# A change to a kernel

A Trainium2 kernel in raw Bass. Each change is traced through the code before it is run; then its result is given, and at the end why.

## The inputs

From the reference program:

~~~python
D_MODEL = 1024
BATCH = 1
SEQ = 1024
DEPTH = 1
DEC_BATCH = 8
DEC_SEQ = 4
PAST_LEN = 8192
PAGE_SIZE = 128
HEAD_DIM = 64
N_HEADS = 8
D_ATTN = N_HEADS * HEAD_DIM
D_CONV = D_MODEL - D_ATTN
CONV_WIDTH = 3
WINDOWS = (128, 512, 2048)
DILATIONS = (1, 4, 16)
MAX_WINDOW = max(WINDOWS)
Q_BLOCK = 128
D_IN = 3 * D_ATTN + 3 * D_CONV
D_FF = -(-8 * D_MODEL // (3 * 256)) * 256
RMS_EPS = 1e-6
ATTN_SCALE = HEAD_DIM ** -0.5
NEG_INF = -1e30
kernel_name = "hymba_longnet_shortconv_step"
_drawn_inputs = setup_inputs
def setup_inputs(seed: int = 0) -> dict:
    key = jax.random.key(seed)
    ks = jax.random.split(key, 16)
    f32 = jnp.float32
    n_buf = min(MAX_WINDOW, PAST_LEN)
    def nrm(k, shape, scale):
        return jax.random.normal(k, shape, f32) * scale
    return {
        'x_prompt': nrm(ks[0], (BATCH, SEQ, D_MODEL), 1.0),
        'x_sample': nrm(ks[1], (DEC_BATCH, DEC_SEQ, D_MODEL), 1.0),
        'state_attn_k': nrm(ks[2], (DEPTH, DEC_BATCH, n_buf, N_HEADS, HEAD_DIM), 1.0),
        'state_attn_v': nrm(ks[3], (DEPTH, DEC_BATCH, n_buf, N_HEADS, HEAD_DIM), 1.0),
        'state_conv': nrm(ks[4], (DEPTH, DEC_BATCH, CONV_WIDTH - 1, D_CONV), 1.0),
        'norm_mix_g': 1.0 + nrm(ks[5], (DEPTH, D_MODEL), 0.01),
        'w_in': nrm(ks[6], (DEPTH, D_MODEL, D_IN), D_MODEL ** -0.5),
        'w_conv': nrm(ks[7], (DEPTH, CONV_WIDTH, D_CONV), CONV_WIDTH ** -0.5),
        'w_out': nrm(ks[8], (DEPTH, D_ATTN + D_CONV, D_MODEL), (D_ATTN + D_CONV) ** -0.5),
        'norm_ffn_g': 1.0 + nrm(ks[9], (DEPTH, D_MODEL), 0.01),
        'w_gate': nrm(ks[10], (DEPTH, D_MODEL, D_FF), D_MODEL ** -0.5),
        'w_up': nrm(ks[11], (DEPTH, D_MODEL, D_FF), D_MODEL ** -0.5),
        'w_down': nrm(ks[12], (DEPTH, D_FF, D_MODEL), D_FF ** -0.5),
        'norm_final_g': 1.0 + nrm(ks[13], (D_MODEL,), 0.01),
    }
def setup_inputs(seed=0):
    import zlib
    import numpy as np
    out = dict(_drawn_inputs(seed))
    spreads = {}
    factors = {'norm_mix_g': 3.827,
     'norm_ffn_g': 39.864,
     'norm_final_g': 30.028,
     'state_attn_k': 2.942,
     'state_attn_v': 3.572}
    for name, (base, spread) in spreads.items():
        noise = np.random.default_rng([zlib.crc32(name.encode()), seed]).standard_normal(out[name].shape)
        drawn = base * np.exp(spread * noise) if base else spread * noise
        out[name] = __import__('jax').numpy.asarray(drawn.astype(out[name].dtype))
    for name, factor in factors.items():
        out[name] = (out[name] * factor).astype(out[name].dtype)
    return out
~~~

## The kernel

This version passes the check below. Parts that the changes do not touch are left out, as marked.

~~~python
from contextlib import ExitStack
import numpy as np
import concourse.bass as bass
from concourse import mybir
F32 = mybir.dt.float32
F32R = mybir.dt.float32r
I32 = mybir.dt.int32
I16 = mybir.dt.int16
ALU = mybir.AluOpType
ACT = mybir.ActivationFunctionType
AX = mybir.AxisListType
P = 128
D = 1024
KT = D // P
# ... lines 15 to 17 left out
TOK = PROMPT + SAMP
# ... lines 19 to 23 left out
FF = 2816
# ... lines 25 to 27 left out
FT = FF // P
HK = FT // 2
# ... lines 30 to 42 left out
STAGE = 2
SLOTS = 2 * RING
RAWS = 4
PAIR_FIRST, PAIR_END = 6, 20
PAIRS = list(range(PAIR_FIRST, PAIR_END, 2))
# ... lines 48 to 54 left out
def build(nc, xT, w, gains, taps, conv_state, state_k, state_v, yT, kT, v_out, conv_tail):
    with ExitStack() as ctx:
# ... lines 57 to 63 left out
        res = resid[:, :].rearrange("p (k t) -> p k t", k=KT)
# ... lines 65 to 81 left out
        w_stage = sb("w_stage", [P, STAGE, 1024])
        w_hi = sb("w_hi", [P, RING, 1024], F32R)
        w_lo = sb("w_lo", [P, RING, 1024], F32R)
        with ExitStack() as ffn:
# ... lines 86 to 94 left out
            raw2 = over("raw2", [P, 1024])
            t_buf = over("t_buf", [P, 2, 512])
        with nc.sbuf_tensor("v_buf", [P, 2, 2048], F32) as v_buf:
            pass
        pt_hi = sb("pt_hi", [P, KT, 256], F32R)
        pt_lo = sb("pt_lo", [P, KT, 256], F32R)
        out32 = sb("out32", [P, 4, CH])
        s_turn = sb("s_turn", [P, 8, P])
        work = sb("work", [P, 4244])
        age_i = sb("age_i", [P, 1024], I16)
        taps_sb = sb("taps_sb", [P, 4, 3])
        cst_sb = sb("cst_sb", [P, 4, NB, 2])
        tail_sb = sb("tail_sb", [P, 4, 18])
        gate_cell = sb("gate_cell", [P, 2])
        r_col = sb("r_col", [P, VT])
        x_own = pair_lo[:, 1, 0:2 * SAMP * KT].rearrange("p (k t) -> p k t", k=KT)
        row_neg, row_sum, row_rec = (sb(n, [P, 8]) for n in ("row_neg", "row_sum", "row_rec"))
        k_s = sb("k_s", [P, 4, SAMP])
        v_s = sb("v_s", [SAMP, DA])
        q_blk = sb("q_blk", [P, 4, NB, NT * HEADS])
        row_i, row_f = sb("row_i", [P, 4], I32), sb("row_f", [P, 4])
        slope_i = sb("slope_i", [P, 1], I32)
        slope_n = sb("slope_n", [P, 1])
        key_i, own_i = sb("key_i", [P, KEYS], I16), sb("own_i", [P, 2, SAMP], I16)
        col_i = sb("col_i", [P, 16], I32)
        s_neg, s_sum, s_rec = (sb(n, [P, 2]) for n in ("s_neg", "s_sum", "s_rec"))
        head_mask = sb("head_mask", [P, HEADS, HD])
        head_i = head_mask[:, :, :].bitcast(I32)
        sel_t = sb("sel_t", [P, 16])
        o_s = sb("o_s", [P, 4, SAMP])
        S1, S2, A11, A12 = (tuple(combo[:, x, q, :].rearrange("p (k t) -> p k t", k=4) for x in range(2)) for q in range(4))
        A22, S4 = (tuple(combo_b[:, q, x, :].rearrange("p (k t) -> p k t", k=4) for x in range(2)) for q in range(2))
        A21 = S1
        S3 = tuple(combo_c[:, x, :].rearrange("p (k t) -> p k t", k=4) for x in range(2))
        MOVING = {"P1": A11, "P2": A12, "P3": S4, "P4": A22, "P5": S1, "P6": S2, "P7": S3}
        y11, y12, y21 = (norms[:, i, :, :] for i in range(3))
        s3_f, y22 = (early[:, 1, 2 * x:2 * x + 2, :].rearrange("p k t -> p (k t)").rearrange("p (k t) -> p k t", k=4)
                     for x in range(2))
        wide_h = evac[:, 0:2, :].rearrange("p a t -> p (a t)")[:, 0:6 * P].rearrange("p (i t) -> p i t", i=6)
        late_units = [tuple(combo_c[:, x, 1024 * i:1024 * i + 1024] for x in range(2)) for i in range(2)]
        ssum_o = evac[:, 2:4, :].rearrange("p a t -> p (a t)")
        b1 = [evac[:, i, :].rearrange("p (x t) -> p x t", x=2) for i in range(2)]
        b2, b3 = (evac[:, i, :].rearrange("p (x t) -> p x t", x=2) for i in (2, 3))
        t1, t2 = t_buf[:, 0, :], t_buf[:, 1, :]
        raws = [w_stage[:, 0, :], w_stage[:, 1, :], raw2[:, :], resid[:, 6336:7360]]
        pair_t = [resid[:, 7360 + 256 * i:7616 + 256 * i] for i in (2, 0, 1, 3)]
        norm_row = norms[:, :, :, :].rearrange("p a k t -> p (a k t)")
        hid_row = hid[:, :, :, :].rearrange("p x i t -> p (x i t)")
        tb1, tb2 = norm_row[:, 4160:4672], norm_row[:, 4672:5184]
        b2_even, b3_even = (norm_row[:, 5280 + HT * i:5280 + HT * (i + 1)].rearrange("p (x t) -> p x t", x=2) for i in range(2))
        block_f = [norm_row[:, HT * i:HT * (i + 1)].rearrange("p (k t) -> p k t", k=2) for i in range(3)]
        def second_place(group, i):
            flat = hid_row[:, 2048 + 2 * HT * group:2048 + 2 * HT * (group + 1)] if i == 4 else qk_place[
                :, 2 * HT * (3 * group + i - 1):2 * HT * (3 * group + i)]
            return [flat[:, HT * x:HT * x + HT].rearrange("p (k t) -> p k t", k=2) for x in range(2)]
        second = [{f"s{i}": second_place(group, i) for i in range(1, 5)} for group in range(2)]
        whole = [A12, A22]
        def corner(group, kq, tq):
            return [t[:, 2 * kq:2 * kq + 2, QC * tq:QC * tq + QC] for t in whole[group]]
        def second_moving(group, p):
            plain = {"p1": (0, 0), "p2": (1, 0), "p4": (1, 1)}
            return corner(group, *plain[p]) if p in plain else second[group][{"p5": "s1", "p6": "s2", "p7": "s3", "p3": "s4"}[p]]
        def b2_of(f):
            return b2_even if f in PAIRED and f % 2 == 0 else b2
        def b3_of(f):
            return b3_even if f in PAIRED and f % 2 == 0 else b3
        def weight_t(f):
            return (tb1, tb2) if f in PAIRED and f % 2 else (t1, t2)
        region = {"a": late[:, :, :, :].rearrange("p a k t -> p (a k t)"),
                  "b": early[:, :, :, :].rearrange("p a k t -> p (a k t)"),
                  "c": third[:, :],
                  "e": evac[:, :, :].rearrange("p a t -> p (a t)")}
        exact = {"a": combo[:, :, :, :].rearrange("p x q n -> p (x q n)"),
                 "b": combo_b[:, :, :, :].rearrange("p q x n -> p (q x n)")}
        def place(at, n=1):
            return region[at[0]][:, HT * at[1]:HT * (at[1] + n)]
        hid_hi, hid_lo = (hid[:, x, :, :].rearrange("p i t -> p (i t)") for x in range(2))
        down_raw = [raw2[:, 0:512], raw2[:, 512:1024], t1, t2, w_stage[:, 0, 0:512], w_stage[:, 0, 512:1024],
                    w_stage[:, 1, 0:512], w_stage[:, 1, 512:1024]]
        y_last = place(("a", 4), 4).rearrange("p (k t) -> p k t", k=KT)
        sq_half = [place(("e", 0)), place(("e", 1))]
        sq_part = [region["e"][:, QC * i:QC * i + QC] for i in range(4)]
        ssum_h = [place(("e", 2)), place(("c", 7))]
        wide = [place(at)[:, P * i:P * i + P] for at in (("c", 6), ("b", 15)) for i in range(3)]
        r_in, r_in2 = early[:, 0, 3, :], early[:, 1, 3, :]
        ssum = work[:, TOK:2 * TOK]
        sq = [work[:, 2112:2112 + TOK], work[:, 3168:3168 + TOK]]
        v_hi = [w_hi[:, QK_UNITS % RING, :], pair_hi[:, 0, 0:1024],
                pt_hi[:, 4:8, :].rearrange("p k t -> p (k t)"), pt_hi[:, 0:4, :].rearrange("p k t -> p (k t)")]
        v_lo = [w_lo[:, QK_UNITS % RING, :], pair_lo[:, 0, 0:1024],
                pt_lo[:, 4:8, :].rearrange("p k t -> p (k t)"), pt_lo[:, 0:4, :].rearrange("p k t -> p (k t)")]
        v_low = early[0:SAMP, 0, 1, 0:512]
        h_c, acc_c = work[:, 0:TOK], work[:, TOK:2 * TOK]
        u_c = work[:, 2 * TOK:2 * TOK + 2 + PROMPT + 6 * NB]
        u_s = u_c[:, 2 + PROMPT:].rearrange("p (b t) -> p b t", b=NB)
        count8 = work[:, 3220:4244]
        bias_h = [[work[:, 0:1024], work[:, TOK:TOK + 1024]],
                  [out32[:, :, :].rearrange("p a t -> p (a t)")[:, 0:1024], work[:, 2 * TOK:2 * TOK + 1024]]]
        key_age, key_a, key_b = (work[:, 960 * i:960 * i + 960] for i in range(3))
        key_t, key_n = (work[:, 2880 + 480 * i:3360 + 480 * i].bitcast(I16) for i in range(2))
        k_ring = [resid[:, 4 * ROW * i:4 * ROW * (i + 1)].rearrange("p (j n) -> p j n", j=4) for i in range(2)]
        key_bias = resid[:, 8 * ROW:8 * ROW + KEYS + 2 * SAMP]
        v_ring = [v_buf[:, i, :].rearrange("p (j n) -> p j n", j=4) for i in range(2)] + [
            early[:, x, 1:3, :].rearrange("p k t -> p (k t)")[:, 0:2048].rearrange("p (j n) -> p j n", j=4) for x in range(2)]
        v_pair = [early[:, x, 2, 0:1024].rearrange("p (j n) -> p j n", j=2) for x in range(2)]
        v_room = [tuple(v[:, 2 * x:2 * x + 2, :] for x in range(2)) for v in v_ring] + [tuple(v_pair)]
        s_row = out32[:, :, :].rearrange("p a t -> p (a t)")[:, 0:ROW]
        o_b = resid[:, 0:512]
        def parts(t, at):
            return t[:, at:at + 1024].rearrange("p (x n) -> p x n", x=2)
        late_l = act_lo[:, 4:8, :].rearrange("p k t -> p (k t)")
        st_q = [parts(qk_place, 5376), parts(late_l, 0)]
        st_k = [parts(qk_place, 6400), parts(late_l, 2048)]
        k_second = parts(late_l, 1024)
        q_begin, k_begin = parts(w_hi[:, 0, :], 0), parts(w_lo[:, 0, :], 0)
        st_v = [v.rearrange("p (k e) -> p k e", k=KT) for v in (
            resid[:, 7424:8448], late[:, 1, 4:8, :].rearrange("p k t -> p (k t)")[:, 3072:4096])]
        row_hi, row_lo = ([t[:, 1:3, :].rearrange("p k t -> p (k t)")[:, TOK - CH + CH * i:TOK + CH * i] for i in range(OUT_RING)]
                          for t in (pair_hi, pair_lo))
        late_p = late[:, 0, 4:8, :].rearrange("p k t -> p (k t)")
        p_turn = [[v_buf[:, b, :].rearrange("p (k t) -> p k t", k=KT) for b in range(2)],
                  [late_p[:, 2048 * b:2048 * b + 2048].rearrange("p (k t) -> p k t", k=KT) for b in range(2)]]
        recip = [q_blk[:, t, 0:4, :].rearrange("p b x -> p (b x)") for t in range(4)]
        o_mixed = [s_turn[:, 4 + 2 * b:6 + 2 * b, :].rearrange("p a t -> p (a t)") for b in range(2)]
        def prow(t, h):
            i = t % KT
            n = P * (i + 1)
            if i == 0:
                return out32[:, :, :].rearrange("p a t -> p (a t)")[:, 1024 + P * h:1024 + P * h + P]
            if i == 1:
                return s_turn[:, 2 * h:2 * h + 2, :].rearrange("p a t -> p (a t)")
            base, room = ((3840, 768), (0, 896), (1792, 1024))[(i - 2) % 3]
            return resid[:, base + room * h:base + room * h + n]
        ps = ctx.enter_context(nc.psum_tensor("ps", [P, 8, 512], F32))
        qk_d = nc.dram_tensor("qk_d", [QK_UNITS, 2, P, PROMPT], F32).ap()
        h_d = nc.dram_tensor("h_d", [2, P, FT, HT], F32).ap()
        t_d = nc.dram_tensor("t_d", [HK, P, 2048], F32).ap()
        res_d = nc.dram_tensor("res_d", [P, KT, TOK], F32).ap()
        consts_in, part_in = sem("consts_in"), sem("part_in")
        x_in = [sem(f"x_in{k}") for k in range(KT)]
        w_in = [sem(f"w_in{i}") for i in range(STAGE)]
        rows_stored = [sem(f"rows_stored{i}") for i in range(OUT_RING)]
        k_ld, v_ld = [sem("k_ld0"), sem("k_ld1")], [sem(f"v_ld{i}") for i in range(3)]
        q_first_in, second_in = sem("q_first_in"), sem("second_in")
        k_first_in, v_in = [sem("k_first_in0"), sem("k_first_in1")], [sem("v_in0"), sem("v_in1")]
        row_hi_made, row_lo_made = sem("row_hi_made"), sem("row_lo_made")
        h_out = [[sem(f"h_out{h}{i}") for i in range(2)] for h in range(2)]
        sums_copied, sums_added, scratch_out = sem("sums_copied"), sem("sums_added"), sem("scratch_out")
        part_in_a = {n: [sem(f"{n}_in{i}") for i in range(3)] for n in ("a11", "a12", "a21", "a22")}
        down_in = [sem(f"down_in{i}") for i in range(DOWN_RAWS)]
        y_out = sem("y_out")
        made = sem("made")
        w_split, part_split = sem("w_split"), sem("part_split")
        half_split, dve_split = sem("half_split"), sem("dve_split")
# ... lines 249 to 267 left out
        half_hi, norm_root = sem("half_hi"), sem("norm_root")
# ... lines 269 to 299 left out
        def raw(what, f):
            return raws[RAW_AT[what, f]]
        def raw_ready(eng, what, f):
            eng.wait_ge(raw_in[RAW_AT[what, f]], 16 * RAW_NO[what, f])
        def split_ready(eng, key):
            if key in DVE_LOWS:
                eng.wait_ge(dve_split, DVE_LOWS.index(key) + 1)
            else:
                eng.wait_ge(half_split, LO_NO[key])
        def half_unit(f, product):
            if f == 0:
                return raw("gate" if product == "G" else "up", f)
# ... lines 312 to 314 left out
            g, u = raw("gate", f), raw("up", f)
            first_t, second_t = weight_t(f)
            return {"P1": g[:, 0:512], "P2": g[:, 512:1024], "P6": second_t, "P7": u[:, 0:512], "P5": first_t,
                    "P4": g[:, 512:1024], "P3": u[:, 512:1024]}[product]
        def half_slots(f, product):
            if product in ("A4", "B4"):
# ... lines 321 to 363 left out
        def down_words(s):
            return down_raw[AT[s] % DOWN_RAWS]
# ... lines 366 to 374 left out
        def out_half(product, m):
            n, h = {"P1": (m, 0), "P2": (m, 0), "P6": (m, 1), "P4": (m, 1), "P5": (m + 4, 1), "P7": (m + 4, 1),
                    "P3": (m + 4, 0)}[product]
            return res[:, n, half(h)].rearrange("p (x t) -> p x t", x=2)
# ... lines 379 to 389 left out
        def _(sp):
            def unit(u, slot=None):
# ... lines 392 to 394 left out
                sp.dma_start(w_stage[:, s, :], w[u]).then_inc(w_in[s], 16)
            sp.dma_start(g_sb[:, :, :], gains).then_inc(x_in[0], 16)
            sp.dma_start(res[:, 0, :], xT[:, 0, :]).then_inc(x_in[0], 16)
            sp.dma_start(w_stage[:, 0, 0:256], w[0][:, 0:256]).then_inc(part_in, 16)
            sp.dma_start(res[:, 1, :], xT[:, 1, :]).then_inc(x_in[1], 16)
            sp.dma_start(w_stage[:, 0, 256:1024], w[0][:, 256:1024]).then_inc(w_in[0], 16)
            for k in range(2, KT):
                sp.dma_start(res[:, k, :], xT[:, k, :]).then_inc(x_in[k], 16)
# ... lines 403 to 538 left out
            for product in ("P6", "P4"):
# ... lines 540 to 543 left out
            for k in range(KT):
                sp.dma_start(res[:, k, :], xT[:, k, :]).then_inc(x_in[k], 16)
# ... lines 546 to 548 left out
            def load_raw(what, f):
                at, no = RAW_AT[what, f], RAW_NO[what, f]
                if no == 1 and at < STAGE:
                    sp.wait_ge(w_split, 2 * (FFN0 - STAGE + at) + 2)
                elif no > 1:
                    was, g = RAW_LOADS[at][no - 2]
                    for key in raw_used(was, g):
                        split_ready(sp, key)
                    if was == "gate" and g in PAIRS:
                        sp.wait_ge(pair_sum, pair_sums(g, "second", 3))
                sp.dma_start(raws[at], w[FFN0 + LOAD[what, f]]).then_inc(raw_in[at], 16)
            def store_hidden(h, f):
                sp.wait_ge((hidden1, hidden2)[h], f + 1)
                if f >= 2:
                    sp.wait_ge(h_out[h][f % 2], 16 * (f // 2))
                sp.dma_start(h_d[h, :, f, :].rearrange("p (x t) -> p x t", x=2), b2_of(f) if h else b1[f % 2]
                             ).then_inc(h_out[h][f % 2], 16)
            def put_away(k):
                sp.dma_start(res_d[:, k, :], res[:, k, :]).then_inc(scratch_out, 16)
            def load_hidden(name, piece):
                i, j = int(name[1]) - 1, int(name[2]) - 1
                k, n = 4 * piece, 3 if piece == 2 else 4
                f = HK * j + k
                sp.dma_start(place(HOME[name][k], n).rearrange("p (k t) -> p k t", k=n),
                             h_d[i, :, f:f + n, :]).then_inc(part_in_a[name][piece], 16)
            def load_down(n):
                s = STEP_ORDER[n]
                i, k = divmod(s, HK)
                if n >= DOWN_RAWS:
                    low_ready(sp, STEP_ORDER[n - DOWN_RAWS], 0)
                product = DOWN_PRODUCTS[i]
                if product in W_PLAIN:
                    x, y = W_PLAIN[product]
                    source = w[DOWN0 + HK * x + k][:, 512 * y:512 * y + 512]
                else:
                    source = t_d[k][:, 512 * W_SUMS[product]:512 * W_SUMS[product] + 512]
                sp.dma_start(down_words(s), source).then_inc(down_in[n % DOWN_RAWS], 16)
            for f in range(2):
                load_raw("gate", f)
                load_raw("up", f)
            load_raw("gate", 2)
            store_hidden(0, 0)
            put_away(0)
            put_away(1)
            store_hidden(1, 0)
            put_away(2)
            put_away(3)
            load_raw("up", 2)
            put_away(4)
            put_away(5)
            load_raw("gate", 3)
            store_hidden(1, 1)
            put_away(6)
            put_away(7)
            load_raw("up", 3)
            store_hidden(0, 1)
            load_raw("gate", 4)
            store_hidden(0, 2)
            store_hidden(1, 2)
            load_raw("up", 4)
            load_raw("gate", 5)
            store_hidden(0, 3)
            store_hidden(1, 3)
            load_raw("up", 5)
            sp.wait_ge(scratch_out, 16 * KT)
            load_raw("gate", 6)
            load_raw("up", 6)
            store_hidden(0, 4)
            store_hidden(1, 4)
            load_raw("up", 7)
            load_raw("gate", 7)
            for a in PAIRS:
# ... lines 621 to 628 stand in the diff
                store_hidden(0, a)
                store_hidden(1, a)
            store_hidden(0, PAIR_END - 1)
# ... lines 632 to 639 stand in the diff
            sp.wait_ge(sums_added, 16 * 20)
            split_ready(sp, (FT - 2, "P3"))
# ... lines 642 to 647 stand in the diff
            load_down(2)
            split_ready(sp, (FT - 1, "P6"))
            sp.wait_ge(t_made, T_BASE[FT - 1] + 4)
            load_down(3)
            split_ready(sp, (FT - 1, "P4"))
            load_down(4)
            load_down(5)
            split_ready(sp, (FT - 1, "P3"))
            load_down(6)
            load_down(7)
            load_hidden("a22", 0)
            sp.wait_ge(gate_done, GATE_NO[FT - 1, "P2"])
            load_hidden("a11", 1)
            sp.wait_ge(gate_done, GATE_NO[FT - 1, "P6"])
            load_hidden("a21", 0)
            load_hidden("a22", 1)
            load_hidden("a21", 1)
            sp.wait_ge(gate_done, GATE_NO[FT - 1, "P5"])
            load_hidden("a11", 2)
            load_hidden("a21", 2)
            for s in range(DOWN_RAWS, DOWN_RAWS + 4):
                load_down(s)
            store_hidden(0, FT - 1)
            store_hidden(1, FT - 1)
            sp.wait_ge(h_out[1][1], 16 * HK)
            load_hidden("a22", 2)
            for s in range(DOWN_RAWS + 4, DOWN_RAWS + 10):
                load_down(s)
            sp.wait_ge(h_out[0][1], 16 * HK)
            for piece in range(3):
                load_hidden("a12", piece)
            for s in range(DOWN_RAWS + 10, DOWN_STEPS):
                load_down(s)
            for q in range(3):
                for k in range(KT):
                    sp.wait_ge(last_done, KT * q + k + 1)
                    sp.dma_start(yT[:, q, k, :], res[:, k, quarter(q)]).then_inc(y_out, 16)
            for k, done in ((0, 2), (2, 4), (4, 5)):
                sp.wait_ge(last_done, 3 * KT + done)
                sp.dma_start(yT[:, 3, k:k + 2, :], y_last[:, k:k + 2, :]).then_inc(y_out, 16)
            sp.wait_ge(y_out, 16 * (3 * KT + 5))
        @block.gpsimd
        def _(pool):
            chain = Chain(pool, pool_chain)
            chain(pool.memset(ident[:, :], 0.0))
            pool.memset(ones[:, :], 1.0).then_inc(made, 1)
            chain(pool.affine_select(out=ident[:, :], in_=ident[:, :], compare_op=ALU.not_equal, fill=1.0,
                                     base=0, pattern=[[-1, P]], channel_multiplier=1))
            def split(u, slot, stage, arrived, released, hi=None, lo=None):
                pool.wait_ge(w_in[stage], arrived)
                if u == OUT0:
                    pool.wait_ge(scored, KT)
                if released is not None:
                    pool.wait_ge(job_done, released)
                    pool.tensor_tensor(gate_cell[:, 0:1], ones[:, 0:1], ones[:, 0:1], ALU.mult)
                hi, lo = (w_hi[:, slot, :], w_lo[:, slot, :]) if hi is None else (hi, lo)
                pool.tensor_copy(hi, w_stage[:, stage, :]).then_inc(w_split, 1)
                pool.wait_ge(w_split, 2 * u + 1)
                pool.tensor_tensor(lo, w_stage[:, stage, :], f32(hi), ALU.subtract).then_inc(w_split, 1)
            def straight(u):
                if QK_UNITS < u < CONV0:
                    split(u, None, u % STAGE, 16 * (u // STAGE + 1), None, v_hi[u - QK_UNITS], v_lo[u - QK_UNITS])
                    return
                before = u - 2 * RING if CONV0 <= u < CONV0 + 2 else u - RING
                if u == CONV0 + 2:
                    before = QK_UNITS
                if u in (OUT0 + 3, OUT0 + 4):
                    split(u, None, u % STAGE, 16 * (u // STAGE + 1), None, *late_units[u - OUT0 - 3])
                    return
                if u >= OUT0 + 5:
                    split(u, u - OUT0 - 5, u % STAGE, 16 * (u // STAGE + 1), jobs_through(u - 5))
                    return
                split(u, u % RING, u % STAGE, 16 * (u // STAGE + 1), jobs_through(before) if u >= RING else None)
            pool.wait_ge(part_in, 16)
            pool.tensor_copy(w_hi[:, 0, 0:256], w_stage[:, 0, 0:256]).then_inc(part_split, 1)
            pool.wait_ge(part_split, 1)
            pool.tensor_tensor(w_lo[:, 0, 0:256], w_stage[:, 0, 0:256], f32(w_hi[:, 0, 0:256]), ALU.subtract
                               ).then_inc(part_split, 1)
            pool.wait_ge(w_in[0], 16)
            pool.tensor_copy(w_hi[:, 0, 256:1024], w_stage[:, 0, 256:1024]).then_inc(w_split, 1)
            pool.wait_ge(w_split, 1)
            pool.tensor_tensor(w_lo[:, 0, 256:1024], w_stage[:, 0, 256:1024], f32(w_hi[:, 0, 256:1024]), ALU.subtract
# ... lines 730 to 801 left out
            def weight_sums(f):
                g, u = raw("gate", f), raw("up", f)
                raw_ready(pool, "gate", f)
                raw_ready(pool, "up", f)
                if f == PAIR_END:
                    split_ready(pool, (f - 2, "P5"))
                    pool.wait_ge(pair_sum, pair_sums(f - 2, "second", 3))
                elif f > 1:
                    split_ready(pool, (f - 1, "P5"))
                    split_ready(pool, (f - 1, "P6"))
                    pool.wait_ge(t_made, T_BASE[f])
                pool.tensor_tensor(t1, u[:, 0:512], g[:, 0:512], ALU.subtract).then_inc(t_made, 1)
                pool.wait_ge(t_made, T_BASE[f] + 1)
                pool.tensor_tensor(t2, u[:, 512:1024], t1, ALU.subtract).then_inc(t_made, 1)
                pool.tensor_tensor(u[:, 0:512], u[:, 512:1024], u[:, 0:512], ALU.subtract).then_inc(t_made, 1)
            def last_weight_sum(f):
                g = raw("gate", f)
                split_ready(pool, (f, "P2"))
                pool.wait_ge(t_made, T_BASE[f] + 3)
                pool.tensor_tensor(g[:, 512:1024], g[:, 512:1024], t2, ALU.subtract).then_inc(t_made, 1)
# ... lines 822 to 825 left out
            def third_sum(f):
                u = raw("up", f)
# ... lines 828 to 846 left out
            add_block("P4", 1, 1, 0)
            straight(OUT0 + 6)
            add_block("P4", 1, 1, 1)
            straight(OUT0 + 7)
            add_block("P4", 1, 1, 2)
            add_block("P4", 1, 1, 3)
# ... lines 853 to 860 left out
            weight_low(1, "P4")
# ... lines 862 to 866 left out
            weight_low(2, "P4")
            weight_low(2, "P3")
            for f in range(3, PAIR_FIRST):
# ... lines 870 to 876 left out
                weight_low(f, "P4")
                weight_low(f, "P3")
            pair_ahead(PAIR_FIRST)
            for a in PAIRS:
                part = (a - PAIR_FIRST) // 2
                for x, product in PAIR_ORDER[6:]:
# ... lines 883 to 890 left out
                    elif (x, product) == (1, "P5"):
                        if 0 <= part < 4:
                            add_block("P4", 1, 0, part)
                        elif part == 4:
                            add_block("P6", 1, 1, 3)
                if a + 2 < PAIR_END:
                    pair_ahead(a + 2)
            f = PAIR_END
# ... lines 899 to 907 left out
            weight_low(f, "P4")
# ... lines 909 to 916 left out
            weight_low(f + 1, "P4")
# ... lines 918 to 923 left out
            for k in range(4, KT):
                pool.tensor_scalar(res[:, k, quarter(3)], res[:, k, quarter(3)], g_sb[:, 2, k:k + 1], None, ALU.mult
                                   ).then_inc(pool_done, 1)
            pool.wait_ge(row_moved, 1)
            for k in (6, 7):
                pool.wait_ge(pool_done, k - 3)
                pool.tensor_tensor(y_last[:, k, :], res[:, k, quarter(3)], sq_part[0], ALU.mult).then_inc(pool_done, 1)
        @block.tensor
        def _(pe):
# ... lines 933 to 1266 left out
            def plain_job(product):
                bank = {"G1": 6, "U1": 2, "G2": 0, "U2": 2}[product]
                split_ready(pe, (0, product[0]))
# ... lines 1270 to 1295 left out
            def gate_job(f, product):
                bank = {"P2": 4, "P4": 0, "P7": 0}.get(product, 6 if f % 2 else 2)
                split_ready(pe, (f, product))
# ... lines 1299 to 1305 left out
                elif product == "P2":
# ... lines 1307 to 1309 left out
                    elif f == PAIR_END:
# ... lines 1311 to 1313 left out
                elif product == "P7":
                    if f == 1:
                        pe.wait_ge(silu2, 1)
                    elif PAIR_FIRST < f <= PAIR_END:
# ... lines 1318 to 1327 left out
                elif product == "P4":
# ... lines 1329 to 1343 left out
            def sub_jobs(a, name):
                group = "AB".index(name[0])
                split_ready(pe, (a, name))
# ... lines 1347 to 1366 left out
            def bank_free(i, m):
                if i:
                    pe.wait_ge(down_put, TILES[i] - 4 + m + 1)
                elif m == 0:
                    pe.wait_ge(gate2, GATED[FT - 1])
                elif m == 1:
                    pe.wait_ge(hidden1, FT - 1)
                elif m == 2:
                    pe.wait_ge(gate1, GATED[FT - 1])
                else:
                    pe.wait_ge(hidden1, FT)
# ... lines 1378 to 1453 left out
        def _(act):
# ... lines 1455 to 1462 left out
            def raw_high(k):
                act.wait_ge(x_in[k], 16 if k else 32)
                act.activation(act_hi[:, k, :], res[:, k, :], ACT.Copy, scale=g_sb[:, 0, k:k + 1]).then_inc(raw_hi, 1)
            def raw_square(k):
                if k >= 3:
                    act.wait_ge(sq_added, k - 2)
                act.activation(sq[k % 2] if k else ssum, res[:, k, :], ACT.Square).then_inc(sq_done, 1)
# ... lines 1470 to 1474 left out
            copy(w_hi[:, 1, :], w_stage[:, 1, :]).then_inc(w_split, 1)
# ... lines 1476 to 1584 left out
            def square(j):
# ... lines 1586 to 1592 left out
                act.activation(ps[:, 5, 0:QC], res[:, n, quarter(c)], ACT.Square).then_inc(h_sq, 1)
# ... lines 1594 to 1629 left out
            def weight_high(f, product):
# ... lines 1631 to 1633 left out
                elif product in ("U", "P3"):
                    raw_ready(act, "up", f)
# ... lines 1636 to 1639 left out
                elif product[0] in "AB":
# ... lines 1641 to 1643 left out
                    else:
                        act.wait_ge(pair_sum, pair_sums(f + (product == "B4"), "fourth", 0))
# ... lines 1646 to 1649 left out
                else:
                    act.wait_ge(t_made, T_BASE[f] + ("P5", "P6", "P7", "P4").index(product) + 1)
                copy(w_hi_row[:, half_slots(f, product)], half_unit(f, product)).then_inc(half_hi, 1)
            def down_highs(s):
# ... lines 1654 to 1656 left out
                if s in EXTRA_NO:
                    if product == "P4":
# ... lines 1659 to 1666 left out
                if product in ("P1", "P2", "P4"):
# ... lines 1668 to 1712 left out
            weight_high(1, "P4")
# ... lines 1714 to 1737 left out
            weight_high(2, "P4")
# ... lines 1739 to 1744 left out
            def next_high(a, n):
                if a < PAIR_END:
# ... lines 1747 to 1757 left out
            weight_high(3, "P4")
            for f in (3, 4):
# ... lines 1760 to 1772 left out
                weight_high(f + 1, "P4")
# ... lines 1774 to 1789 left out
            for a in PAIRS:
# ... lines 1791 to 1809 left out
                weight_high(a, "B4")
# ... lines 1811 to 1819 left out
                if a + 2 == PAIR_END:
                    next_high(a + 2, 5)
            for f in range(PAIR_END, FT - 1):
# ... lines 1823 to 1833 left out
                weight_high(f + 1, "P4")
            keep_p1(FT - 1)
            weight_high(FT - 1, "P3")
            silu_first(FT - 1)
            keep_u2(FT - 1)
            down_highs(0)
            down_highs(1)
            keep_p7(FT - 1)
            down_highs(2)
            down_highs(3)
            silu_second(FT - 1)
            down_highs(4)
            down_highs(5)
            def late_square(h, m):
# ... lines 1848 to 1856 left out
                act.activation(sq_half[m % 2] if m else ssum_h[h], res[:, 4 + m, half(h)], ACT.Square).then_inc(last_sq, 1)
            def part_square(q, m):
                act.wait_ge(down_put, PART_PUT[q] + m + 1)
                act.wait_ge(last_ss, 11 * (q // 2) + 3 + (m + 1 if q % 2 else 0))
                act.activation(sq_part[m], res[:, m, quarter(q)], ACT.Square).then_inc(last_sq, 1)
# ... lines 1862 to 1902 left out
        def _(dve):
# ... lines 1904 to 1958 left out
            def normal(out, k, kk, h):
                dve.wait_ge(half_spread, h + 1)
                dve.scalar_tensor_tensor(out[:, k, :].rearrange("p (x t) -> p x t", x=2),
                                         res[:, kk, half(h)].rearrange("p (x t) -> p x t", x=2), g_sb[:, 1, kk:kk + 1],
# ... lines 1963 to 1969 left out
            def raw_low(k):
                dve.wait_ge(raw_hi, k + 1)
                dve.scalar_tensor_tensor(act_lo[:, k, :], res[:, k, :], g_sb[:, 0, k:k + 1], f32(act_hi[:, k, :]),
# ... lines 1973 to 1991 left out
            dve.tensor_tensor(w_lo[:, 1, :], w_stage[:, 1, :], f32(w_hi[:, 1, :]), ALU.subtract).then_inc(w_split, 1)
# ... lines 1993 to 2266 left out
            def add_product(j):
                n, c = OUT_ORDER[j]
                dve.wait_ge(job_done, IN_JOBS + j + 1)
                dve.wait_ge(x_in[n], 32 if n else 48)
                dve.tensor_tensor(res[:, n, quarter(c)], ps[:, j % OUT_BANKS, 0:QC], res[:, n, quarter(c)],
# ... lines 2272 to 2289 left out
            def second_gate(f):
                dve.wait_ge(gate_done, GATE_NO[f, "P4"])
# ... lines 2292 to 2306 left out
            def third_weight_sum():
                g, u = raw("gate", 2), raw("up", 2)
                raw_ready(dve, "gate", 2)
                raw_ready(dve, "up", 2)
                split_ready(dve, (1, "P5"))
                split_ready(dve, (1, "P6"))
                dve.wait_ge(t_made, 4)
                dve.tensor_tensor(t1, u[:, 0:512], g[:, 0:512], ALU.subtract).then_inc(t_made, 1)
            def third_weight_sums():
                u = raw("up", 2)
                dve.wait_ge(t_made, 5)
                dve.tensor_tensor(t2, u[:, 512:1024], t1, ALU.subtract).then_inc(t_made, 1)
# ... lines 2319 to 2337 left out
            def pair_first_sum(f):
                g, u = raw("gate", f), raw("up", f)
                first_t = weight_t(f)[0]
                raw_ready(dve, "gate", f)
                raw_ready(dve, "up", f)
                if f == PAIR_FIRST:
                    split_ready(dve, (f - 1, "P5"))
                    dve.wait_ge(t_made, THIRD_BASE)
                elif f > PAIR_FIRST + 1:
                    split_ready(dve, (f - 2, "P5"))
                dve.tensor_tensor(first_t, u[:, 0:512], g[:, 0:512], ALU.subtract).then_inc(pair_sum, 1)
            def pair_second_sum(f):
                u = raw("up", f)
# ... lines 2351 to 2353 left out
            def pair_fourth_sum(f):
                g = raw("gate", f)
                a = f - f % 2
                split_ready(dve, (a, "A4" if f % 2 else "A1"))
                dve.wait_ge(pair_sum, pair_sums(f, "t", 1))
                dve.tensor_tensor(g[:, 512:1024], g[:, 512:1024], weight_t(f)[1], ALU.subtract).then_inc(pair_sum, 1)
            def first_pair_sum(a, name):
                w11, w12 = (raw("gate", a + x)[:, 512:768] for x in range(2))
                if name == "first":
                    raw_ready(dve, "gate", a)
                    raw_ready(dve, "gate", a + 1)
                    if a > PAIR_FIRST:
                        split_ready(dve, (a - 2, "B3"))
                else:
                    split_ready(dve, (a, "A3"))
# ... lines 2369 to 2432 left out
            def put_down(i, m):
                dve.wait_ge(tile_done, TILES[i] + m + 1)
                if i == 0:
                    dve.wait_ge(x_in[m], 48 if m else 64)
                elif i == 2:
                    dve.wait_ge(x_in[m + 4], 48)
# ... lines 2439 to 2441 left out
            def put_part(q, m):
                dve.wait_ge(tile_done, PART_PUT[q] + m + 1)
                out = res[:, m, quarter(q)]
# ... lines 2445 to 2468 left out
            def last_normals(q, ks):
                dve.wait_ge(last_spread, q + 1)
                for k in ks:
                    out = res[:, k, quarter(q)] if q < 3 else y_last[:, k, :]
                    dve.scalar_tensor_tensor(out, res[:, k, quarter(q)], g_sb[:, 2, k:k + 1],
# ... lines 2474 to 2583 left out
            for a in PAIRS:
                b, n = a + 1, a + 2
                more = n < PAIR_END
# ... lines 2587 to 2625 left out
            for f in range(PAIR_END, FT):
# ... lines 2627 to 2668 left out
            last_reciprocals(1)
            put_part(3, 0)
            last_means(2)
            last_normals(1, range(2))
            last_reciprocals(2)
            last_normals(1, range(2, KT))
            add_part_square(3, 0)
            last_normals(2, range(4))
            put_part(3, 1)
            add_part_square(3, 1)
            last_normals(2, range(4, KT))
            put_part(3, 2)
            add_part_square(3, 2)
            put_part(3, 3)
            last_means(3)
            last_reciprocals(3)
            last_normals(3, range(4))
            dve.wait_ge(pool_done, 2)
            pair = res[:, 4:6, quarter(3)]
            dve.tensor_tensor(y_last[:, 4:6, :], ps[:, ROW_BANK[3], 0:QC].unsqueeze(1).broadcast_to([P, 2, QC]), pair, ALU.mult
                              ).then_inc(last_done, 1)
class Chain:
    def __init__(self, eng, sem):
        self.eng, self.sem, self.base, self.n = eng, sem, 0, 0
    def __call__(self, ins):
        ins.then_inc(self.sem, 1)
        self.n += 1
        self.eng.wait_ge(self.sem, self.base + self.n)
    def loop(self, it, per, turns):
        self.base, self.per, self.turns = it * per, per, turns
        return self.n
    def end(self, start):
        assert self.n - start == self.per, (self.n - start, self.per)
        self.base, self.n = 0, start + self.per * self.turns
QK_ORDER = [(n, c) for n in range(QK_UNITS) for c in range(NC)]
OUT_ORDER = [(n, c) for c in range(4) for n in (0, 1)] + [(2, c) for c in range(4)] + [
    (n, c) for h in range(2) for n in range(3, OUT_UNITS) for c in (2 * h, 2 * h + 1)]
OUT_JOBS = len(OUT_ORDER)
HALF_END = [max(j for j, (n, c) in enumerate(OUT_ORDER) if c // 2 == h) + 1 for h in range(2)]
COLUMNS_BEHIND, ROWS_BEHIND = HALF_END[0] + 1, HALF_END[0] + 3
RSTD_BANK = [6, 0]
HALF_TILES = [0, P, QC - P]
CONV_RING = 5
OUT_RING = 4
IN_BANK = 2
OWN_BANK = IN_BANK + (VT - 1) % 6
STEPS = 4 * KT
FIRST_KEYS_BEHIND = [1, 2]
SCORES_BEHIND = {1: (0, 1), 5: (2, 3)}
LATE_SCORES_BEHIND = {3: (4, 5), 11: (6, 7)}
VALUES_BEHIND = {3: (0, 1, 2), 11: (3, 4, 5, 6), 18: (7, 8, 9), 22: (10, 11, 12), 25: (13,)}
VALUE_ROOM = [0, 1, 2, 3, 0, 1, 2, 0, 1, 4, 0, 1, 4, 0]
VALUES_LOADED = [16, 16, 32, 32, 32, 32, 48, 48, 48, 80, 64, 64, 112, 80]
VALUES_GONE = [0, 0, 0, 0, 1, 2, 3, 5, 6, 7, 8, 9, 10, 11]
PRODUCTS = ["P1", "P2", "P6", "P7", "P5", "P4", "P3"]
FIRST_GATES = [(0, "G1"), (0, "U1"), (1, "P1"), (1, "P2"), (0, "G2"), (0, "U2"), (1, "P7"), (2, "P1"), (1, "P4"), (1, "P6"),
               (2, "P2"), (1, "P5"), (2, "P7"), (2, "P6"), (1, "P3"), (2, "P5"), (2, "P4"), (2, "P3")]
FIRST_POS = {(0, "G"): 0, (0, "U"): 2, (1, "P1"): 4, (1, "P2"): 5, (1, "P7"): 10, (2, "P1"): 11, (1, "P4"): 6, (1, "P6"): 7,
             (2, "P2"): 8, (1, "P5"): 9, (2, "P7"): 12, (2, "P6"): 13, (1, "P3"): 14, (2, "P5"): 15, (2, "P4"): 16, (2, "P3"): 17}
SUB_SLOTS = {"1": ("p1", "p2"), "2": ("p6", "p7"), "3": ("p5", "p4"), "4": ("p3",)}
SUB_ORDER = [p for name in "1234" for p in SUB_SLOTS[name]]
SUBS = 2 * len(SUB_ORDER)
BLOCK_LOWS = {"p7": 1, "p5": 2, "p6": 3, "p3": 4}
PAIR_ORDER = [(0, "P1"), (1, "P1"), (0, "A1"), (0, "P6"), (0, "A2"), (1, "P6"), (0, "A3"), (0, "P7"), (0, "A4"), (0, "P5"),
              (0, "B1"), (1, "P7"), (0, "B2"), (1, "P5"), (0, "B3"), (0, "P3"), (0, "B4"), (1, "P3")]
PRODUCTS_AHEAD = ["P1", "P2", "P6", "P7", "P5", "P4"]
PAIRED = range(PAIR_FIRST, PAIR_END)
ORDER = FIRST_GATES + [(f, n) for f in range(3, PAIR_FIRST) for n in PRODUCTS] + [(a + x, n) for a in PAIRS for x, n in PAIR_ORDER] + [
    (f, n) for f in range(PAIR_END, FT) for n in PRODUCTS]
LOADS = [(what, f) for f in range(FT) for what in ("gate", "up")]
LOAD = {what: i for i, what in enumerate(LOADS)}
DOWN0 = FFN0 + len(LOADS)
# ... lines 2741 to 2747 stand in the diff
THIRD_BASE = 4 * (PAIR_FIRST - 1)
T_BASE = {f: 4 * (i - 1) + (len(PAIRED) if f >= PAIR_END else 0) for f, i in GATED.items()}
BLOCK_SUMS, FIRST_PARTS = 16, 32
POS, GATE_NO, HI_NO, LO_NO, GATE_AT, SUB_AT = {}, {}, {}, {}, {}, {}
DVE_LOWS = [(2, "P2"), (1, "P5"), (2, "P7"), (2, "P6")]
def sub_no(a, name, p):
    return SUBS * ((a - PAIR_FIRST) // 2) + len(SUB_ORDER) * "AB".index(name) + SUB_ORDER.index(p) + 1
def pair_sums(f, kind, i):
    b = f % 2
    if kind == "first" and f > PAIR_FIRST and i == 3:
        return 14 * ((f - PAIR_FIRST) // 2) + 6
    return 14 * ((f - PAIR_FIRST) // 2) + {"t": 6 * b + 1, "first": 3, "fourth": 9 + b, "second": 11}[kind] + i
def lay_out():
    pos, no, splits = 0, 0, []
    for what in ORDER:
        if what[1][0] not in "AB":
            no += 1
            GATE_NO[what] = no
    for what in ORDER:
        if what[0] == 0:
            if what[1][1] == "1":
                POS[0, what[1][0]] = at = FIRST_POS[0, what[1][0]]
                splits.append((0, what[1][0]))
                GATE_AT[at] = GATE_AT[at + 1] = GATE_NO[0, what[1][0] + "2"]
                pos += 2
        else:
            POS[what] = FIRST_POS.get(what, pos)
            if what in GATE_NO:
                GATE_AT[POS[what]] = GATE_NO[what]
            else:
                SUB_AT[POS[what]] = sub_no(what[0], what[1][0], SUB_SLOTS[what[1][1]][-1])
            splits.append(what)
            pos += 1
    HI_NO.update({key: i + 1 for i, key in enumerate(splits)})
    LO_NO.update({key: i + 1 for i, key in enumerate(k for k in splits if k not in DVE_LOWS)})
    return pos
DOWN_POS = lay_out()
DOWN_PRODUCTS = ["P1", "P6", "P5", "P3", "P2", "P7", "P4"]
CHAIN_STARTS = ["P1", "P2", "P7"]
DOWN_STEPS = len(DOWN_PRODUCTS) * HK
LAST_STEP = DOWN_STEPS - HK
DOWN_RAWS = 8
POOL_STEPS = 6
FIRST_SUMS = 3
DOWN_FROM = {"P1": "a11", "P6": "a11", "P5": "s1", "P3": "s1", "P2": "a12", "P7": "a21", "P4": "a22"}
W_PLAIN = {"P1": (0, 0), "P3": (1, 1), "P2": (1, 0)}
W_SUMS = {"P5": 0, "P7": 1, "P4": 2, "P6": 3}
MINUS = ["P5", "P3", "P7"]
HOME = {"a11": [("a", i) for i in range(8, 19)],
        "a21": [("a", i) for i in (4, 5, 6, 7, 20, 21, 22, 23)] + [("c", i) for i in range(3)],
        "a22": [("a", i) for i in range(24, 32)] + [("c", i) for i in range(3, 6)],
        "a12": [("b", i) for i in range(HK)],
        "s1": [("a", i) for i in range(4)] + [("b", i) for i in range(11, 15)] + [("a", 19), ("b", 15), ("c", 6)]}
EXTRA = [(("a", 8), ("a", 10)), (("a", 12), ("a", 14)), (("a", 16), ("a", 0)), (("a", 2), ("b", 11)), (("b", 13), ("a", 18))]
SUMS_NO = {(n, k): 3 * k + x for k in range(HK) for n, x in (("P5", 1), ("P7", 2), ("P6", 3))}
SUMS_NO.update({("P3", k): 3 * HK + k + 1 for k in range(HK)})
SPLIT = ["P2", "P4"]
TILES = [4 * (i + len([n for n in DOWN_PRODUCTS[:i] if n in SPLIT])) for i in range(len(DOWN_PRODUCTS))]
EXTRA_NO = {HK * i + SLOTS + e: e for i in (4, 6) for e in range(len(EXTRA))}
RING_STEPS = [x for x in range(DOWN_STEPS) if x not in EXTRA_NO]
RING_NO = {x: r for r, x in enumerate(RING_STEPS)}
def step_order():
    out = []
    for i, product in enumerate(DOWN_PRODUCTS):
        for k in range(HK if product not in SPLIT else SLOTS):
            out.append(HK * i + k)
            if product in SPLIT and k < HK - SLOTS:
                out.append(HK * i + SLOTS + k)
    return out
STEP_ORDER = step_order()
AT = {x: n for n, x in enumerate(STEP_ORDER)}
# ... lines 2819 to 2823 left out
def raw_used(what, f):
    if f == 0:
        return [(0, "G" if what == "gate" else "U")]
    if what == "up":
        return [(f, "P3"), (f, "P7")]
    if f in PAIRED:
        return [(f, "B1") if f % 2 == 0 else (f - 1, "B4")]
    return [(f, "P4")]
# ... lines 2832 to 2909 left out
def weight_units(w_in, w_out, w_gate, w_up, w_down):
# ... lines 2911 to 2919 left out
    units += [tile({"gate": w_gate, "up": w_up}[what], P * f) for what, f in LOADS]
    units += [w_down[P * f:P * f + P, :] for f in range(FT)]
# ... lines 2922 to 2958 left out
~~~

## The check

Each version is built for the chip and then run in the instruction-level simulator with its race detector on. The run must end, and the outputs must be finite and agree with the reference within bounds. A version can fail by a data race, a semaphore race, a deadlock, NaN or inf, wrong values, a read of memory that it has not written, or a refusal by the build. The simulator fills memory that was never written with NaN and refuses most reads of bytes that still belong to an earlier tile.

## Change 1, to the kernel above

~~~diff
--- before.py
+++ after.py
@@ -621,8 +621,8 @@
                 n = a + 2
                 store_hidden(0, a - 1)
                 store_hidden(1, a - 1)
-                load_raw(*(("gate", n) if n < PAIR_END else ("up", n)))
-                load_raw(*(("up", n) if n < PAIR_END else ("gate", n)))
+                load_raw("gate", n)
+                load_raw("up", n)
                 if n < PAIR_END:
                     load_raw("gate", n + 1)
                 load_raw("up", n + 1)
@@ -632,8 +632,7 @@
             store_hidden(1, PAIR_END - 1)
             load_raw("gate", FT - 1)
             sp.wait_ge(sub_done, SUBS * len(PAIRS))
-            split_ready(sp, (PAIR_END - 2, "B4"))
-            for k in range(KT):
+            for k in range(KT - 2):
                 sp.dma_start(res[:, k, :], res_d[:, k, :]).then_inc(x_in[k], 16)
             store_hidden(0, FT - 2)
             store_hidden(1, FT - 2)
@@ -642,6 +641,9 @@
             split_ready(sp, (FT - 2, "P7"))
             load_down(0)
             load_down(1)
+            split_ready(sp, (FT - 2, "P4"))
+            for k in range(KT - 2, KT):
+                sp.dma_start(res[:, k, :], res_d[:, k, :]).then_inc(x_in[k], 16)
             sp.wait_ge(gate_done, GATE_NO[FT - 1, "P1"])
             load_hidden("a11", 0)
             split_ready(sp, (FT - 1, "P5"))
@@ -2741,7 +2743,7 @@
 RAW_AT = {(what, f): (2 * f + x) % 3 for f in range(PAIR_FIRST) for x, what in enumerate(("gate", "up"))}
 RAW_AT.update({("gate", f): 3 - f % 2 for f in PAIRED})
 RAW_AT.update({("up", f): f % 2 for f in PAIRED})
-RAW_AT.update({("up", PAIR_END): 2, ("gate", PAIR_END): 0, ("up", FT - 1): 1, ("gate", FT - 1): 0})
+RAW_AT.update({("gate", PAIR_END): 3, ("up", PAIR_END): 0, ("up", FT - 1): 1, ("gate", FT - 1): 2})
 RAW_LOADS = [[what for what in RAW_AT if RAW_AT[what] == at] for at in range(RAWS)]
 RAW_NO = {what: i + 1 for loads in RAW_LOADS for i, what in enumerate(loads)}
 GATED = {f: i + 1 for i, f in enumerate((1, 2, 3, 4, 5, 20, 21))}
~~~

### Trace

1. The diff, hunk by hunk.
 - Loop over `PAIRS`: for n = 20 the loads become gate 20 then up 20, where up came first before. This touches `raw_in`.
 - Before the third load of `res`: `split_ready(sp, (PAIR_END - 2, "B4"))` goes, and only rows 0 to 5 reload there. This touches `resid`, `res_d` and `x_in`.
 - After `load_down(1)`: a wait on (20, "P4"), then rows 6 and 7 reload.
 - `RAW_AT`: gate 20 moves from place 0 to 3, up 20 from 2 to 0, gate 21 from 0 to 2; up 21 stays at 1.

2. The places are `raws = [w_stage[:, 0, :], w_stage[:, 1, :], raw2[:, :], resid[:, 6336:7360]]`. With TOK = 1056, row 6 of `res` is words 6336 to 7391 and row 7 is 7392 to 8447. Place 3 lies in row 6. `pair_t` covers 7360 to 8383, so it shares no word with place 3.

3. Are the new loads ordered after the old contents?
 - Gate 20 at place 3 follows gate 18. It waits for (18, "B1") and `pair_sums(18, "second", 3)`.
 - Up 20 at place 0 follows up 18: waits (18, "P3"), (18, "P7").
 - Up 21 at place 1 follows up 19: waits (19, "P3"), (19, "P7").
 - Gate 21 at place 2 follows gate 19: `raw_used` gives (18, "B4").
 These cover the splits that release each old content. The order of keys within each place also matches issue order: place 3 takes gates 6, 8, ..., 18, 20, so gate 20 has number 8 and waits for 128.

4. Does the removed B4 wait leave rows 0 to 5 open? `load_raw("gate", FT - 1)` stands just above on the same engine and now contains that very wait, and `sub_done` is still awaited. The removed line is replaced by an equal one.

5. Are rows 6 and 7 safe? Gate 20 feeds P1, P2 and P4 and the sums. The last is (20, "P4"), whose fourth sum rewrites `g[:, 512:1024]`. The new wait on (20, "P4") precedes the reload, and LO_NO places it after P1, P2, P6, P7 and P5 of f = 20. `put_down` at i = 2 waits `x_in[m + 4]` for 48: initial 16, second 32, third 48. The counts hold, and rows 4 to 7 have their first such wait there.

6. Could the new wait block for ever? The pool performs `weight_low(20, "P4")` from gate and up 20, both issued earlier by sp. Nothing printed after the new wait on sp feeds that split. No cycle shows in the printed lines.

7. Who else writes the places that changed owner? `down_raw = [raw2[:, 0:512], raw2[:, 512:1024], t1, t2, w_stage[:, 0, 0:512], ...]` is unchanged. `down_words(s)` uses `AT[s] % DOWN_RAWS`; steps 0 and 1 go to the two halves of `raw2`. These are words 0 to 511 and 512 to 1023, now the home of gate 21.

8. What does sp await before `load_down(0)`? It awaits `store_hidden` for f = 20, `sums_added` 320, (20, "P3") and (20, "P7"). Formerly `raw2` held up 20, whose uses are exactly P3 and P7. For n < 8 `load_down` adds no wait of its own. Nothing there names f = 21.

9. Is gate 21 already consumed by then through some other chain? Its readers are (21, "P1") on `g[:, 0:512]`, (21, "P2"), the fourth sum and (21, "P4") on `g[:, 512:1024]`, and `t1 = u - g`. `LO_NO` follows ORDER, where (20, "P3") is immediately before (21, "P1"). So `half_split` reaching (20, "P3") leaves all seven lows of f = 21 outstanding. `hidden1` and `hidden2` of 21 units concern f = 20. The `sums_added` producer is left out, but 20 is its count of down-weight sums and no printed line ties it to gate 21.

10. Is there a later guard? `split_ready(sp, (FT - 1, "P4"))` stands before `load_down(4)`, which guards `w_stage[:, 0, :]`, the former place of gate 21. It comes after the writes to `raw2`. Moreover sp does not wait for `raw_in[2]` before `load_down(0)`, so the gate 21 DMA and the down DMA are also unordered by sp; the Trainium skill's DMA page says only a completion semaphore orders two DMAs.

11. Forecast: the restoration of rows 6 and 7 is guarded, but `load_down(0)` and `load_down(1)` write `raw2` with no order against ACT, pool and the fourth sum using gate 21. Wrong weights could follow, yet the detector should meet the unordered accesses first.

Verdict before the run: it fails with a data race (chance of passing: 4 in 100).

### Result

The version failed with a data race.

~~~text
RaceCondition: Single-core race (core 0)
WRITE(raw2) without proper synchronization with prior op READ(raw2) which is Pool instruction #423, but this WRITE is only synchronized with Pool instructions through #422. The current op is SDMA packets on HWDGE queue of SP (qSPDynamicHW) engines 0,1,2,3,4,5,6,7,8,9,10,11,12,13,14,15 (#280 on engine 0).
Prior Instruction I-1735 :  PL TensorTensor wait:S[half_hi]>=176 out=[dt.float32r@w_lo_set+1536:[[3072, 128], [1, 512]]] in=[dt.float32@raw2_set+512:[[1024, 128], [1, 512]], dt.float32@w_hi_set+1536:[[3072, 128], [1, 512]]] op=AluOpType.subtract  update:S[half_split]++1
Current Instruction I-617 :  SP DMACopy out=[dt.float32@raw2_set+512:[[1024, 128], [1, 512]]] in=[dt.float32@in_w_set+10092544:[[1024, 128], [1, 512]]] queue=qSPDynamicHW mode=Copy oob_is_err=True cce_op=AluOpType.bypass single_packet=False ant_dge_precooked=True  update:S[down_in1]+=16
~~~

## Trying a fix

Steps 7 to 10 found it. I-617, with `down_in1` and `raw2` offset 512, is `load_down(1)`. I-1735 waits for `half_hi` 176, which is `HI_NO[21, "P4"]`: the low split of gate 21. Both `raw2` loads belong behind the existing (21, "P4") wait.

~~~diff
--- before.py
+++ after.py
@@ -640,6 +640,4 @@
             split_ready(sp, (FT - 2, "P3"))
             split_ready(sp, (FT - 2, "P7"))
-            load_down(0)
-            load_down(1)
             split_ready(sp, (FT - 2, "P4"))
             for k in range(KT - 2, KT):
@@ -653,4 +651,6 @@
             load_down(3)
             split_ready(sp, (FT - 1, "P4"))
+            load_down(0)
+            load_down(1)
             load_down(4)
             load_down(5)
~~~

The low of (21, "P4") follows its high and the fourth sum, so its wait covers the last use of both halves of `raw2`. No wait is added and each `down_in` semaphore keeps its counts. The risk is a cycle: some left-out line before that split could need down words 0 or 1. The printed `down_highs(0)` stands after `weight_high(FT - 1, "P3")`, which makes this unlikely. A second hidden race around the moved rows of `res` is the other risk. Chance of passing: 85 in 100.

The patched version passed the check.

The pass confirms that the (21, "P4") wait covers both `raw2` writes and that the later loads cause no deadlock; the patched version was not run on a chip. The patch cures the fault with an existing wait. It gives up issuing loads 0 and 1 ahead of loads 2 and 3. A (21, "P4") wait before `load_down(0)` would also guard both; that was not run. Neither moved load was tested alone. The sentence that both loads belong behind that wait claims too much, since only `load_down(1)` was reported. `load_down(0)` overwrites `g[:, 0:512]`, whose readers, the P1 split and the first weight sum, come before the P4 low, and SP is ordered with Pool up to that low. Moving it was therefore likely not needed; the Pool callers that would settle it are left out.

## Why change 1 failed

A down load may overwrite a staging place only after the last reader of the weights now in it. In the passing kernel `raw2` held up 20, and the waits for (20, "P3") and (20, "P7") protected it. The upper half of gate 21, which the (21, "P4") low reads, needs its own guard. The Trainium skill's architecture page calls unsynchronised access to the same memory a real hazard. On a chip, down weights could enter the low part of (21, "P4"); not run.

The trace in hindsight. The forecast was right. Steps 7 to 10 decided it: new home of gate 21, old waits, P4 guard too late. Step 11 overreaches with "no order against ACT, pool and the fourth sum": the message has SP ordered with Pool through #422, directly before the P4 low. The low waits for its high, which waits for the fourth sum, so `last_weight_sum`, a Pool instruction, is ordered too. Step 9's seven outstanding lows hold for `half_split` alone (166 against 172 for P4), not for all of SP's waits. Step 8's "exactly P3 and P7" omits the weight sums, which also read up 20; P3 and P7 are only the splits that `raw_used` names for its release. Step 10's unordered gate 21 DMA is likely wrong for the same reason as step 11, and no race was reported for `load_down(0)`. The Pool callers and the `sums_added` producer are left out. The pass of the patched version supports steps 3 to 6.

To carry over. When a change moves tensors between reused staging places, match every later overwrite of each place with the last reader of its new occupant, including overwrites the diff does not touch, such as those through `down_raw`.
